# A change to a kernel

A Trainium2 kernel in Tile. Each change is traced through the code before it is run; then its result is given, and at the end why.

## The inputs

From the reference program:

~~~python
D_MODEL = 1024
BATCH = 1
SEQ = 512
DEPTH = 1
SB_HEADS = 16
SB_HEAD_DIM = 64
SB_WIDTH = SB_HEADS * SB_HEAD_DIM
RET_HEADS = 4
RET_QK_DIM = 256
RET_V_DIM = 2 * RET_QK_DIM
RET_QK_WIDTH = RET_HEADS * RET_QK_DIM
RET_V_WIDTH = RET_HEADS * RET_V_DIM
N_BRANCH = 2
BLOCK = 128
D_FF = -(-8 * D_MODEL // (3 * 256)) * 256
ROPE_BASE = 10000.0
EPS = 1e-6
N_MOD = 6
IN_SPLITS = (SB_WIDTH, 2 * SB_WIDTH, 3 * SB_WIDTH,
             3 * SB_WIDTH + RET_QK_WIDTH,
             3 * SB_WIDTH + 2 * RET_QK_WIDTH,
             3 * SB_WIDTH + 2 * RET_QK_WIDTH + RET_V_WIDTH,
             3 * SB_WIDTH + 2 * RET_QK_WIDTH + 2 * RET_V_WIDTH)
IN_WIDTH = 3 * SB_WIDTH + 2 * RET_QK_WIDTH + 2 * RET_V_WIDTH + N_BRANCH * D_MODEL
kernel_name = 'hybrid_stickbreaking_retention_block'
_drawn_inputs = setup_inputs
def setup_inputs(seed: int = 0) -> dict:
    key = jax.random.key(seed)
    ks = jax.random.split(key, 14)
    def nrm(k, shape, fan_in):
        return jax.random.normal(k, shape, jnp.float32) * (fan_in ** -0.5)
    x = jax.random.normal(ks[0], (BATCH, SEQ, D_MODEL), jnp.float32)
    c = jax.random.normal(ks[1], (BATCH, D_MODEL), jnp.float32)
    w_ada = nrm(ks[2], (DEPTH, D_MODEL, N_MOD * D_MODEL), D_MODEL)
    b_ada = 0.02 * jax.random.normal(ks[3], (DEPTH, N_MOD * D_MODEL), jnp.float32)
    g_norm1 = 1.0 + 0.02 * jax.random.normal(ks[4], (DEPTH, D_MODEL), jnp.float32)
    w_in = nrm(ks[5], (DEPTH, D_MODEL, IN_WIDTH), D_MODEL)
    b_branch = 0.02 * jax.random.normal(ks[6], (DEPTH, N_BRANCH * D_MODEL), jnp.float32)
    w_proj_sb = nrm(ks[7], (DEPTH, SB_WIDTH, D_MODEL), SB_WIDTH)
    w_proj_ret = nrm(ks[8], (DEPTH, RET_V_WIDTH, D_MODEL), RET_V_WIDTH)
    w_out = nrm(ks[9], (DEPTH, D_MODEL, D_MODEL), D_MODEL)
    g_norm2 = 1.0 + 0.02 * jax.random.normal(ks[10], (DEPTH, D_MODEL), jnp.float32)
    w_ffn_in = nrm(ks[11], (DEPTH, D_MODEL, 2 * D_FF), D_MODEL)
    w_ffn_out = nrm(ks[12], (DEPTH, D_FF, D_MODEL), D_FF)
    g_final = 1.0 + 0.02 * jax.random.normal(ks[13], (D_MODEL,), jnp.float32)
    return {'x': x, 'c': c, 'w_ada': w_ada, 'b_ada': b_ada, 'g_norm1': g_norm1,
            'w_in': w_in, 'b_branch': b_branch, 'w_proj_sb': w_proj_sb,
            'w_proj_ret': w_proj_ret, 'w_out': w_out, 'g_norm2': g_norm2,
            'w_ffn_in': w_ffn_in, 'w_ffn_out': w_ffn_out, 'g_final': g_final}
def setup_inputs(seed=0):
    import zlib
    import numpy as np
    out = dict(_drawn_inputs(seed))
    spreads = {}
    factors = {'g_norm1': 4.474, 'b_branch': 8.0, 'g_norm2': 4.448, 'g_final': 2.784}
    for name, (base, spread) in spreads.items():
        noise = np.random.default_rng([zlib.crc32(name.encode()), seed]).standard_normal(out[name].shape)
        drawn = base * np.exp(spread * noise) if base else spread * noise
        out[name] = jnp.asarray(drawn.astype(out[name].dtype))
    for name, factor in factors.items():
        out[name] = (out[name] * factor).astype(out[name].dtype)
    return out
~~~

## The kernel

This version passes the check below. Parts that the changes do not touch are left out, as marked.

~~~python
from contextlib import ExitStack
import numpy as np
import concourse.bacc as _bacc
import concourse.bass as bass
import concourse.tile as tile
from concourse import mybir
from concourse._compat import with_exitstack
from concourse.bass_utils import run_bass_kernel_spmd
F32 = mybir.dt.float32
F32R = mybir.dt.float32r
I32 = mybir.dt.int32
AF = mybir.ActivationFunctionType
# ... lines 13 to 15 left out
P = 128
D = 1024
S = 512
# ... lines 19 to 22 left out
RK = 256
# ... lines 24 to 27 left out
WCOLS = 1024
C_Q, C_K, C_V = 0, 1024, 2048
C_RQ, C_RK, C_RV, C_RG, C_BR = 3072, 4096, 5120, 7168, 9216
PE_SHIFT = (0,)
FF_CHUNKS = ((0, 1), (1, 2), (3, 2), (5, 2), (7, 2), (9, 2))
def weight_plan():
    plan = []
    def add(key, src, r0, nk, cols):
        plan.append((key, src, r0, nk, cols))
    def rng(a, n):
        return [(a, n)]
    for kt in range(KT):
        add(("start", kt), "w_in", kt * P, 1, [(C_RQ, 256), (C_RK, 256), (C_RV, 512)])
    groups = [(("vg", h), (C_RV + h * RV, C_RG + h * RV)) for h in range(1, RH)] + [("sv", (C_V, C_V + 512))]
    for name, cols in groups:
        for half in range(2):
            for c in range(2):
                for piece in range(2):
                    add((name, half, c, piece), "w_in", half * 512 + piece * 256, 2, rng(cols[c], 512))
    for p in range(8):
        add(("sq", p), "w_in", 0, 8, rng(C_Q + p * P, P))
        add(("sk", p), "w_in", 0, 8, rng(C_K + p * P, P))
    for h in range(RH):
        if h:
            for half in range(2):
                for c, at in enumerate((C_RQ, C_RK)):
                    add(("qk", h, half, c), "w_in", half * 512, 4, rng(at + h * RK, RK))
        else:
            for part in range(4):
                add(("rg", 0, part), "w_in", part * 256, 2, rng(C_RG, 512))
        for i in range(4):
# ... lines 59 to 65 stand in the diff
    for p in range(NF // 2):
        for half, c in ((0, 0), (0, 1), (1, 1), (1, 0)):
            add(("ff", p, half, c), "w_ffn_in", half * 512, 4, rng(c * DFF + p * 256, 256))
    for c, (p0, n) in enumerate(FF_CHUNKS):
        for i in range(4):
            add(("fo", c, i), "w_ffn_out", p0 * 256, 2 * n, rng(i * 256, 256))
    return plan
BUFS = dict(raw=3, araw=2, whi=4, wlo=4, h=8, q=8, v=4, s=8, qp=2, o=8, t=7, ps=4, z=3, av=1, sm=12)
PLAN = weight_plan()
WIDX = {e[0]: n for n, e in enumerate(PLAN)}
ADA = (
    [(j, 8 + j) for j in range(8)]
    + [(16 + 2 * i, 17 + 2 * i) for i in range(4)]
# ... lines 79 to 81 left out
SM_BADA, SM_G1, SM_G2, SM_GF, SM_BB, SM_C, SM_N = 0, 48, 56, 64, 72, 88, 96
GEO = ((0, 0, 0, 512), (1, 0, 128, 384), (2, 0, 256, 256), (2, 256, 384, 128))
# ... lines 84 to 87 left out
def kernel_body(
# ... lines 89 to 91 left out
    wp: bass.AP,
# ... lines 93 to 96 left out
):
    nc = tc.nc
    cpool = ctx.enter_context(tc.tile_pool(name="cpool", bufs=1))
    wpool = ctx.enter_context(tc.tile_pool(name="wpool", bufs=1))
    apool = ctx.enter_context(tc.tile_pool(name="apool", bufs=1))
    pspool = ctx.enter_context(tc.tile_pool(name="pspool", bufs=8, space=PSUM))
    dpool = ctx.enter_context(tc.tile_pool(name="dpool", bufs=1, space=DRAM))
    uid = [0]
    def nm(s):
        uid[0] += 1
        return f"{s}_{uid[0]}"
    def ps():
        return pspool.tile([P, S], F32, tag="ps", bufs=BUFS["ps"], name=nm("ps"))
    def psa():
        return pspool.tile([P, S], F32, tag="av", bufs=BUFS["av"], name=nm("av"))
    def psz():
        return pspool.tile([P, S], F32, tag="z", bufs=BUFS["z"], name=nm("z"))
    def pair(tag):
        return apool.tile([P, 2, S], F32R, tag=tag, bufs=BUFS[tag], name=nm(tag))
    def tmp():
        return apool.tile([P, S], F32, tag="t", bufs=BUFS["t"], name=nm("t"))
    def otile():
        return apool.tile([P, S], F32, tag="o", bufs=BUFS["o"], name=nm("o"))
    def small(n, dt=F32):
        return cpool.tile([P, n], dt, tag=f"sm{n}{dt}", bufs=BUFS["sm"], name=nm("sm"))
# ... lines 122 to 125 left out
    def table(src):
        t = wpool.tile([P, WCOLS], F32, tag="wlo", bufs=BUFS["wlo"], name=nm("table"))
        nc.sync.dma_start(t[:, : src.shape[1]], src)
        return t
    sm = cpool.tile([P, SM_N], F32, name="sm")
    cact = wpool.tile([P, D], F32, tag="whi", bufs=BUFS["whi"], name="cact")
    nc.sync.dma_start(sm, smalls)
    xpairs = [apool.tile([P, 2 * S], F32, tag="q", bufs=BUFS["q"], name=nm("x")) for _ in range(KT // 2)]
# ... lines 134 to 149 left out
    ccol, g1b = mod[:, 0:KT], mod[:, KT : 2 * KT]
    negones = cpool.tile([P, P], F32R, name="negones")
    nc.vector.tensor_scalar_mul(negones, ones, -1.0)
    def load_raw(src, n, tag="raw"):
        raw = wpool.tile([P, WCOLS], F32, tag=tag, bufs=BUFS[tag], name=nm(tag))
        nc.sync.dma_start(raw[:, :n], src[:, :n])
        return raw
    def split(dst_hi, dst_lo, src, scale=1.0, eng=None):
        nc.scalar.activation(dst_hi, src, AF.Copy, scale=scale)
        if isinstance(scale, float) and scale == 1.0:
            return (eng or nc.vector).tensor_sub(dst_lo, src, f(dst_hi))
        return nc.vector.scalar_tensor_tensor(
            dst_lo, src, scale, f(dst_hi), op0=ALU.mult, op1=ALU.subtract
# ... lines 163 to 169 stand in the diff
        n = nk * nc_cols
# ... lines 171 to 177 stand in the diff
        return nc.tensor.matmul(o, lhs, rhs, start=start, stop=stop, skip_group_check=True).ins
    def mm3(o, lh, ll, rh, rl, start, stop):
        mm(o, lh, rh, start, False)
        mm(o, lh, rl, False, False)
        mm(o, ll, rh, False, stop)
    def gemm(o, w, acts, start=True, stop=True, t0=0, t1=S, ks=None):
        hi, lo = w
        n = len(acts)
        for k in ks or range(n):
            a = acts[k]
            ah, al = a if isinstance(a, tuple) else (a[:, 0, :], a[:, 1, :])
            mm3(o, hi[:, k, :], lo[:, k, :], ah[:, t0:t1], al[:, t0:t1],
                start and k == 0, stop and k == n - 1)
            if k == 2 and due:
                due.pop()()
    def ada_raw(n, tag):
        raws = []
        for half in range(2):
            raw = (apool if tag == "s" else wpool).tile([P, D], F32, tag=tag, bufs=BUFS[tag], name=nm(tag))
            nc.sync.dma_start(raw, wada[2 * n + half])
            raws.append(raw)
        return raws
    def ada(n, raws):
        pair_cols = []
        for raw, c in zip(raws, ADA[n]):
            col = small(1)
            nc.vector.scalar_tensor_tensor(
                raw, raw, 1.0, cact, op0=ALU.mult, op1=ALU.mult, accum_out=col
            )
            nc.vector.tensor_add(mod[:, c : c + 1], col, sm[:, SM_BADA + c : SM_BADA + c + 1])
            pair_cols.append(mod[:, c : c + 1])
        return pair_cols
    def gain(scale, g):
        a = small(1)
        nc.vector.scalar_tensor_tensor(a, scale, 1.0, g, op0=ALU.add, op1=ALU.mult)
        return a
    def sumsq(x, acc, eng=None):
        sq = tmp()[:, : x.shape[-1]]
        nc.scalar.activation(sq, x, AF.Square)
        if acc is None:
            return sq
        (eng or nc.vector).tensor_add(acc, acc, sq)
        return acc
    def colsum(o, sq, first=True, last=True):
        for b in range(4):
            mm(o[:, b : b + 1], sq[:, b * P : (b + 1) * P], ones[:, 0:1],
               first and b == 0, last and b == 3)
    def rsqrt(v):
        y, t, w = (small(4)[:, : v.shape[-1]] for _ in range(3))
# ... lines 227 to 229 left out
        nc.vector.tensor_scalar(
            y.bitcast(I32), y.bitcast(I32), -1, 0x5F1FFFF9, op0=ALU.mult, op1=ALU.add
# ... lines 232 to 238 left out
        nc.vector.tensor_scalar(t, w, 0.375, -1.25, op0=ALU.mult, op1=ALU.add)
        nc.vector.tensor_mul(t, t, w)
        nc.vector.scalar_tensor_tensor(y, t, 1.875, y, op0=ALU.add, op1=ALU.mult)
        return y, -k
    def rsqrt_act(v):
        y, t, w = (small(4)[:, : v.shape[-1]] for _ in range(3))
# ... lines 245 to 248 left out
        nc.vector.scalar_tensor_tensor(y, t, 1.5, y, op0=ALU.add, op1=ALU.mult)
        return y, 1.0
    HALVES = (slice(0, 256), slice(256, 512))
    def rsqrt_rows(o, out):
        both = tmp()
        y, t = both[:, 0:256], both[:, 256:512]
        nc.scalar.activation(t, o, AF.Ln, scale=1.0 / D, bias=eps)
        nc.scalar.activation(y, t, AF.Exp, scale=-0.5)
        nc.vector.scalar_tensor_tensor(t, y, -0.5 / D, y, op0=ALU.mult, op1=ALU.mult)
        nc.vector.scalar_tensor_tensor(t, o, D * EPS, t, op0=ALU.add, op1=ALU.mult)
        nc.vector.scalar_tensor_tensor(out, t, 1.5, y, op0=ALU.add, op1=ALU.mult)
    def sigmoid_tables():
        return tc.keep_in_program_order(nc.scalar.preload_act_table_set("sigmoid_and_others"))
    def ln_exp_tables():
        return tc.keep_in_program_order(
            nc.scalar.preload_act_table_set("natural_log_exp_and_others")
        )
    last_diag = [None]
    def bcast(yc, o=None):
        y, cst = yc
        o = o or psz()
        for b in range(4):
            dg = cpool.tile([P, P], F32, tag="diag", bufs=3, name=nm("diag"))
# ... lines 272 to 276 left out
    def rms(o, n):
        v = small(4)
        nc.vector.tensor_scalar(v, o[:, 0:4], 1.0 / n, EPS, op0=ALU.mult, op1=ALU.add)
        return rsqrt_act(v)
    def modulated(x, r, a, sh):
        xn = tmp()
        nc.vector.tensor_mul(xn, x, r)
        nc.scalar.activation(xn, xn, AF.Identity, bias=sh, scale=a)
        h = pair("h")
        split(h[:, 0, :], h[:, 1, :], xn)
        return h
    def ada_load(n):
        res = {}
        for half in (1, 0) if n == 0 else (0, 1):
            raw = apool.tile([P, D], F32, tag="s", bufs=BUFS["s"], name=nm("sraw"))
            nc.sync.dma_start(raw, wada[2 * n + half])
            res[half] = raw
        return res
    def start_weight(kt):
        raw = load_raw(wp[WIDX[("start", kt)]], WCOLS)
        hi = wpool.tile([P, WCOLS], F32R, tag="whi", bufs=BUFS["whi"], name=nm("whi"))
        lo = wpool.tile([P, WCOLS], F32R, tag="wlo", bufs=BUFS["wlo"], name=nm("wlo"))
        return raw, hi, lo
    raws, wts = {}, {}
    for kt in range(2):
        raws[kt] = ada_load(kt)
        wts[kt] = start_weight(kt)
    nc.sync.dma_start(con[:, P:], consts[:, P:NCON])
    cols_, mods, ts, hs = {}, {}, {}, []
    def dot(n, half):
        col = small(1)
        raw = raws[n][half]
        nc.vector.scalar_tensor_tensor(
            raw, raw, 1.0, cact, op0=ALU.mult, op1=ALU.mult, accum_out=col
        )
        cols_[n, half] = col
    def dot_pe(n):
        o = ps()
# ... lines 315 to 318 left out
    def mod_shift(n):
        sh = shifts[:, n : n + 1] if n else small(1)
        b = SM_BADA + n
        nc.scalar.activation(sh, cols_[n, 0], AF.Identity, bias=sm[:, b : b + 1])
        mods[n, 0] = sh
    def mod_gain(n):
        a = small(1)
        nc.scalar.activation(a, cols_[n, 1], AF.Identity, bias=g1b[:, n : n + 1],
                             scale=sm[:, SM_G1 + n : SM_G1 + n + 1])
        mods[n, 1] = a
    def w_hi(n):
        raw, hi, _ = wts[n]
        nc.scalar.activation(hi, raw, AF.Copy)
    def w_lo(n):
        raw, hi, lo = wts[n]
# ... lines 334 to 340 left out
    def h_hi(n, hv=ALL):
        if n == len(hs):
            hs.append(pair("h"))
        nc.scalar.activation(hs[n][:, 0, hv], ts[n][:, hv], AF.Identity, bias=mods[n, 0])
    def h_lo(n):
        nc.vector.scalar_tensor_tensor(
            hs[n][:, 1, :], ts[n], mods[n, 0], f(hs[n][:, 0, :]), op0=ALU.add, op1=ALU.subtract
        )
    with tc.manual_schedule(engines={nc.vector.engine, nc.scalar.engine, nc.tensor.engine}):
        nc.scalar.preload_act_table_set("natural_log_exp_and_others")
        busy = ps()
        def keep_busy(n, busy=busy):
            for _ in range(n):
                mm(busy, negones, negones[:, 0:1].to_broadcast([P, S]), True, True)
        keep_busy(5)
        c = sm[:, SM_C : SM_C + KT]
        nc.scalar.activation(ccol, c, AF.Exp, scale=-1.0)
        nc.vector.tensor_scalar(ccol, ccol, 1.0, None, op0=ALU.add)
# ... lines 359 to 364 left out
        nc.vector.scalar_tensor_tensor(
            g1b, sm[:, SM_BADA + KT : SM_BADA + 2 * KT], 1.0, sm[:, SM_G1 : SM_G1 + KT],
            op0=ALU.add, op1=ALU.mult,
# ... lines 368 to 370 left out
        for j in range(KT):
# ... lines 372 to 380 left out
            elif j == 6:
                nc.scalar.activation(cact[:, S:], cb[1], AF.Copy)
        s0, s1 = (psz()[:, 0:256] for _ in range(2))
# ... lines 384 to 399 left out
        nc.scalar.activation(ts[0][:, h0], ts[0][:, h0], AF.Identity, bias=mods[0, 0])
        rsqrt_rows(s1, r1[:, h1])
        h_t(0, h1)
        nc.scalar.activation(ts[0][:, h1], ts[0][:, h1], AF.Identity, bias=mods[0, 0])
        hs.append(pair("h"))
        w_hi(1)
        qk_ps = [ps() for _ in range(3)] + [psa()]
        v_ps = [ps()] + [psz() for _ in range(3)]
# ... lines 408 to 413 left out
        for kt in range(KT):
            nx = kt + 1
# ... lines 416 to 418 left out
            if kt and nx < KT and nx not in PE_SHIFT:
                dot(nx, 0)
            if kt:
                h_lo(kt)
            raw, hi, lo = wts[kt]
            ah, al = hs[kt][:, 0, :], hs[kt][:, 1, :]
            z = kt == KT - 1
            if kt == 0:
# ... lines 427 to 429 left out
            elif z:
# ... lines 431 to 447 left out
            if kt == 5:
                nc.scalar.activation(hs[0][:, 0, :], ts[0], AF.Copy)
            elif z:
                nc.vector.tensor_sub(hs[0][:, 1, :], ts[0], f(hs[0][:, 0, :]))
# ... lines 452 to 464 left out
    def sb_qk_store(p, qp, kp):
        qhl, khl = pair("qp"), pair("qp")
        split(qhl[:, 0, :], qhl[:, 1, :], qp, 0.125)
        split(khl[:, 0, :], khl[:, 1, :], kp)
        kt_ = pair("q")
        for hf in range(2):
            r = slice(hf * HD, hf * HD + HD)
            qt = pair("q")
            nc.sync.dma_start(f(qt[0:HD]), f(qhl[r]))
            nc.sync.dma_start(f(qt[HD:P]), f(qhl[r]))
            nc.sync.dma_start(f(kt_[0:HD, hf, :]), f(khl[r, 0, :]))
            nc.sync.dma_start(f(kt_[HD:P, hf, :]), f(khl[r, 1, :]))
            sbq[2 * p + hf] = qt
            sbk[2 * p + hf] = kt_[:, hf, :]
    def sb_qk(p):
        qp, kp = ps(), ps()
        gemm(qp, weight(("sq", p)), hs)
        gemm(kp, weight(("sk", p)), hs)
        low = last_low[0]
# ... lines 484 to 490 left out
    def sticks():
        sets = []
        for _ in range(2):
            big, rest = [raw_quarter("s") for _ in range(2)], tmp()
# ... lines 495 to 500 left out
    def sb_front(h):
        q, k = sbq[h], sbk[h]
        z = [psz(), psz(), psz()]
        for i, bank, c, _ in reversed(SEG):
# ... lines 505 to 509 left out
        for segs in ((3,), (2, 0), (1,)):
            for (t4, t1), scale in (((n4, n1), -1.0), ((b4, b1), 1.0)):
                for i, bank, c, at in (SEG[i] for i in segs):
                    w = (i + 1) * P - 1
                    t = t1 if i == 1 else t4
                    nc.scalar.activation(t[:, at : at + w], z[bank][:, c : c + w], AF.Sigmoid, scale=scale)
# ... lines 516 to 521 left out
    def sb_turn(n4, n1, b4, b1):
        at = [ps(), ps(), psa()]
        for i, _, _, a in reversed(SEG):
# ... lines 525 to 530 left out
        for bank in (1,0,2):
            w = TBANKW[bank]
            avs[bank] = hl = pair("s")
            ins = split(hl[:, 0, :w], hl[:, 1, :w], at[bank][:, :w])
        return avs, ins
    def sb_out(h, avs):
        vt = sbv[h // 4]
        o = psa()
        r, hf = (h % 4) // 2, h % 2
        for j in (3, 1, 0, 2):
            bank, c = TGEO[j]
            w = S - j * P
            v = vt[j // 2][:, j % 2, r * 256 + hf * P : r * 256 + hf * P + P]
# ... lines 544 to 546 left out
        nc.scalar.activation(u, o, AF.Copy)
# ... lines 548 to 556 left out
    def rotary(p1, p2):
        res = []
        for c1, c2, op in ((cosT, sinT, ALU.subtract), (sinT, cosT, ALU.add)):
            m1, m2 = tmp(), tmp()
            nc.vector.tensor_mul(m1, p1, c1)
            nc.vector.tensor_mul(m2, p2, c2)
            nc.vector.tensor_tensor(m1, m1, m2, op=op)
            hl = pair("q")
            split(hl[:, 0, :], hl[:, 1, :], m1)
            res.append(hl)
        return res
    def tok_proj_wide(banks, ws):
        for part, key in enumerate(ws):
            hi, lo = weight(key)
            for k in range(2):
                h = hs[2 * part + k]
# ... lines 573 to 578 left out
    def ret_v(banks):
        vt = [pair("v") for _ in range(4)]
        for t, o in zip(vt, banks):
            split(t[:, 0, :], t[:, 1, :], o)
        return vt
    def ret_scores(h, qk):
        q1, q2, k1, k2 = qk
        z = [psz(), psz(), psz()]
        st = {}
        for j in (3, 2, 1, 0):
            bank, c, t0, w = GEO[j]
            js = slice(j * P, (j + 1) * P)
            for n, (q, k) in enumerate(((q1, k1), (q2, k2))):
                mm3(z[bank][:, c : c + w], k[:, 0, js], k[:, 1, js], q[:, 0, t0:S], q[:, 1, t0:S],
                    n == 0 and j != 2, n == 1)
        for j in (3, 2, 1, 0):
            bank, c, t0, w = GEO[j]
            if bank not in st:
                st[bank] = pair("s")
            hl = st[bank]
            split(hl[:, 0, c : c + w], hl[:, 1, c : c + w], z[bank][:, c : c + w],
                  gk[:, h * 4 + j : h * 4 + j + 1])
        for bank, c, _, _ in reversed(GEO):
            causal(st[bank], c)
        return st
    def ret_scale(h, ssq):
        v = small(4)
        nc.vector.tensor_mul(v, ssq, gq2[:, h * 4 : h * 4 + 4])
        nc.vector.tensor_scalar(v, v, 1.0, EPS, op0=ALU.mult, op1=ALU.add)
# ... lines 608 to 610 left out
    def ret_out(h, st, vt):
        banks = [psz(), psz(), psz(), psa()]
        ssq = small(4)
        for b, o in enumerate(banks):
            for j in range(b + 1):
                bank, c, t0, _ = GEO[j]
                at = c + b * P - t0
                x, y = (st[bank][:, i, at : at + P] for i in range(2))
                mm(o, x, vt[j][:, 0, :], j == 0, False)
                mm(o, x, vt[j][:, 1, :], False, False)
                mm(o, y, vt[j][:, 0, :], False, j == b)
            nc.scalar.activation(tmp(), o, AF.Square, accum_out=ssq[:, b : b + 1])
        return banks, ret_scale(h, ssq)
    def ret_silu(h):
        banks = [ps() for _ in range(4)]
        tok_proj_wide(banks, [("rg", h, part) for part in range(4)])
        sgs = []
        for o in banks:
            sg = tmp()
            nc.scalar.activation(sg, o, AF.Silu)
            sgs.append(sg)
        return sgs
    def ret_gate(h, banks, y, sgs, between=lambda: None):
        for b, (o, sg) in enumerate(zip(banks, sgs)):
            nc.vector.scalar_tensor_tensor(sg, o, y[:, b : b + 1], sg, op0=ALU.mult, op1=ALU.mult)
        ys = []
        for e, o in enumerate((psz(), psz(), psz(), psa())):
            for b, sg in enumerate(sgs):
                nc.tensor.transpose(o[:, b * P : (b + 1) * P], sg[:, e * P : (e + 1) * P], ident)
            hl = pair("s")
# ... lines 641 to 648 stand in the diff
    vspill = dpool.tile([8, P, 2, S], F32, name="vspill")
    def ret_proj(h, ys, before=lambda i: None):
        for i in range(4):
            before(i)
            hi, lo = weight(("pr", h, i))
            for c in range(2):
                o = ps()
                gemm(o, (hi[:, :, c * P : (c + 1) * P], lo[:, :, c * P : (c + 1) * P]), ys)
                t = otile()
                nc.scalar.activation(t, o, AF.Copy)
                if h == 0:
                    nc.sync.dma_start(spill[2 * i + c], t)
                else:
# ... lines 662 to 668 stand in the diff
        return g, two[:, S:]
    def ret_mix(d):
        g, r = gate(8 + d)
        nc.sync.dma_start(r, spill[d])
        late_mixes.append((d, g, r))
    late_mixes = []
    def ret_mixed():
        while late_mixes:
# ... lines 677 to 684 stand in the diff
        n = later.pop(0)
        return n, ada_raw(n, tag)
    def ada_after(ins, loaded=None):
        with tc.issue_after(ins.ins):
            n, raws = loaded or ada_early()
            sh, sc = ada(n, raws)
            if 12 <= n < 20:
                j = n - 12
                gains2.append((gain(sc, sm[:, SM_G2 + j : SM_G2 + j + 1]), sh))
    def quarter(tag):
        return pair(tag).rearrange("p a b -> p (a b)")
    def tiles(t):
        return t.rearrange("p (k c) -> p k c", k=4)
    def raw_quarter(tag):
        return apool.tile([P, 2 * S], F32, tag=tag, bufs=BUFS[tag], name=nm(tag))
    def wtile(tag):
        if tag in ("s", "h", "q", "v"):
            return quarter(tag)
        return wpool.tile([P, WCOLS], F32R, tag=tag, bufs=BUFS[tag], name=nm(tag))
    def low_dma(src, hi, lo):
        nc.scalar.activation(lo, f(hi), AF.Copy, scale=-1.0)
        nc.gpsimd.dma_start(lo, src.bitcast(F32R), accum_op=ALU.add)
        return hi, lo
    def split_dma(src, hi, lo):
        return low_dma(src, high(src, hi), lo)
    def high(t, hi):
        nc.scalar.activation(hi, t, AF.Copy)
        return hi
    def low(t, hi, lo):
        last_low[0] = nc.vector.tensor_sub(lo, t, f(hi))
        return hi, lo
    def sv_acts():
        def part_of(lo, kh, th):
            return [hs[4 * kh + k][:, lo, th * 256 : th * 256 + 256] for k in range(4)]
        acts = {}
        for key, kh, th in (("A11", 0, 0), ("A12", 1, 0), ("A22", 1, 1)):
            acts[key] = part_of(0, kh, th), part_of(1, kh, th)
# ... lines 722 to 725 left out
        def parts(t, tag):
            n = 2 if tag == "o" else 4
            his, los = [], []
            for k in range(0, 4, n):
                hi, lo = (
                    apool.tile([P, n * 256], F32R, tag=tag, bufs=BUFS[tag], name=nm(tag)) for _ in range(2)
                )
                src = t[:, k * 256 : (k + n) * 256]
                nc.scalar.activation(hi, src, AF.Copy)
# ... lines 735 to 746 left out
        yield acts
        t, s3 = raw_quarter("s"), raw_quarter("s")
        both = cpool.tile([P, 4], F32, name="both")
        nc.vector.tensor_add(both, shifts[:, 0:4], shifts[:, 4:8])
        s_sum(t, a21, [both[:, k : k + 1] for k in range(4)], a22, ALU.add, ALU.add)
        yield
        acts["S1"] = parts(t, "q")
        s_sum(t, t, low_k, a11, ALU.subtract, ALU.subtract)
        yield
        acts["S2"] = parts(t, "q")
        yield
        for k in range(4):
            nc.vector.tensor_sub(s3[:, k * 256 : k * 256 + 256], a11[k][0], a21[k][0])
        yield
        acts["S3"] = parts(s3, "qp")
        s_sum(t, a12, high_k, t, ALU.add, ALU.subtract)
        yield
        acts["S4"] = parts(t, "o")
        yield
    def sv_raw(name, half, c, piece, tag):
        if tag == "s":
            r = raw_quarter(tag)
        else:
            r = wpool.tile([P, WCOLS], F32, tag=tag, bufs=BUFS[tag], name=nm(tag))
        nc.sync.dma_start(r, wp[WIDX[name, half, c, piece]])
        return r
    def sv_parts(raw, dma=False, tags=("whi", "wlo")):
        hi, lo = wtile(tags[0]), wtile(tags[1])
        return split_dma(raw, hi, lo) if dma else low(raw, high(raw, hi), lo)
    def sv_product(key, pieces, banks=None):
        ah, al = sacts[key]
        first = banks is None
        banks = banks or [ps(), ps()]
        for n, (hi, lo) in enumerate(pieces):
            for k in range(2):
                wh, wl = (t[:, k * 512 : k * 512 + 512] for t in (hi, lo))
                for b, o in enumerate(banks):
                    c = slice(b * P, b * P + P)
                    x, y = ah[2 * n + k][:, c], al[2 * n + k][:, c]
                    mm(o, x, wh, first and n == 0 and k == 0, False)
# ... lines 787 to 790 left out
    def sv_store(n, hc, srcs):
        for g in range(2):
            vt = vts[2 * hc + g, n] = pair("v" if hc == 0 else "s")
            for b in range(2):
                t4 = vt[:, b, :].rearrange("p (r s d) -> p r s d", r=2, s=4)
                src = srcs[b][:, g * 256 : g * 256 + 256].rearrange("p (r s d) -> p r s d", r=2, s=2)
                split(t4[:, :, 0:4:3, :], t4[:, :, 1:3, :], src)
            if hc:
                nc.sync.dma_start(vspill[2 * g + n], f(vt))
    rvts, rsgs = {}, {}
    def rv_store(n, hc, srcs):
        for b in range(2):
# ... lines 803 to 806 left out
            else:
                vt = rvts[2 * n + b] = pair("v")
                split(vt[:, 0, :], vt[:, 1, :], srcs[b])
    PI = range(2)
    def sub(a, b, out):
        for x, y, o in zip(a, b, out):
            nc.vector.tensor_sub(o, x, y)
    def seven(name, h, gate, store, scores=lambda: None, outs=lambda: None, first=False, early=3):
        w1, b11, b12, b22 = [], [], [], []
        def ahead(i):
            if i == 0 and not b11:
                b11.extend(sv_raw(name, 0, 0, n, "s") for n in PI)
                b12.extend(sv_raw(name, 0, 1, n, "araw") for n in PI)
            elif i == 1 and not w1:
# ... lines 821 to 827 stand in the diff
                nc.scalar.activation(t, o, AF.Copy)
            return us
        if first:
            ahead(0)
            ahead(1)
            x = sv_product("A11", w1)
# ... lines 834 to 839 stand in the diff
            x = sv_product("A11", w1)
        z = copied(x, [ps() for _ in PI])
        w2 = [sv_parts(r) for r in b21]
        loaded = [ada_early("s") for _ in range(early)]
        w6 = [sv_parts(t) for t in b22]
        sub(b21, b22, b21)
        store(0, 0, sv_product("A12", w2, x))
        w5 = [sv_parts(t) for t in b11]
        for two in loaded:
            ada_after(last_low[0], two)
        sv_product("S2", w6, z)
        u2 = copied(z, [tmp() for _ in PI])
        w7 = [sv_parts(t) for t in b12]
        v = sv_product("S1", w5)
        b22 = [sv_raw(name, 1, 1, n, "s") for n in PI]
        w4 = [sv_parts(t) for t in b21]
        sv_product("S3", w7, z)
        c22 = copied(z, [tmp() for _ in PI])
        scores()
        for t, o in zip(c22, v):
            nc.vector.tensor_add(t, t, o)
        store(1, 1, c22)
        w3 = [sv_parts(t) for t in b22]
        store(1, 0, sv_product("A22", w4, z))
        outs()
        for t, o in zip(u2, sv_product("S4", w3, v)):
            nc.vector.tensor_add(t, t, o)
        store(0, 1, u2)
    def quarter_product(key, w, o, first=False):
        hi, lo = (tiles(t) for t in w)
        ah, al = sacts[key]
        for i in PI:
            c, oc = slice(i * P, i * P + P), o[:, i * 256 : i * 256 + 256]
# ... lines 873 to 887 stand in the diff
        nc.vector.tensor_sub(b11, b12, b11)
        w5 = sv_parts(b11)
        nc.vector.tensor_sub(b12, b22, b12)
        w3 = sv_parts(b22)
        nc.vector.tensor_sub(b22, b22, b11)
        x, z, v = ps(), ps(), ps()
        quarter_product("A11", w1, x, True)
# ... lines 895 to 923 stand in the diff
    sgs = ret_silu(0)
    steps = sv_acts()
    sacts = next(steps)
    for _ in steps:
        pass
    outs = ret_out(0, st, vt)
    for h in range(3):
        ys = []
# ... lines 932 to 946 stand in the diff
    def sb_v(g):
        sbv[g] = [pair("v") for _ in PI]
# ... lines 949 to 955 stand in the diff
            fn(d)
    for p in PI:
# ... lines 958 to 965 stand in the diff
            ins = act_table
            if h:
                if h % 8 == 1 and h > 8:
                    sb_v(2)
                    sb_v(3)
                avs, ins = sb_turn(*fronts.pop(h - 1))
            if h < 16:
                fronts[h] = sb_front(h)
                sb_scan(*fronts[h])
            with tc.issue_after(ins.ins):
                sb_sums()
                ret_mixed()
            if h:
                if h % 2:
                    o_sb[h // 2] = otile()
                due.append(lambda: sb_out(h - 1, avs))
    for h in range(17):
# ... lines 983 to 998 stand in the diff
        split(hl[:, 0, :], hl[:, 1, :], o_sb[j])
        acts.append(hl)
    ms = []
    for d in range(8):
        o = ps()
        gemm(o, weight(("ps", d)), acts)
# ... lines 1005 to 1010 stand in the diff
        ins = split(hl[:, 0, :], hl[:, 1, :], t)
# ... lines 1012 to 1017 stand in the diff
            c = half.start + b * P
            mm(o[:, b : b + 1], sq[:, c : c + P], ones[:, 0:1], b == 0, b == 1)
        return o
    def half_scale(o, then=lambda: None):
        v = small(4)[:, 0:2]
        nc.vector.tensor_scalar(v, o[:, 0:2], 1.0 / D, EPS, op0=ALU.mult, op1=ALU.add)
        then()
        y, cst = rsqrt_act(v)
        dgs = []
        for b in range(2):
            dg = cpool.tile([P, P], F32, tag="diag", bufs=3, name=nm("diag"))
            nc.vector.tensor_scalar(dg, ident, y[:, b : b + 1], cst, op0=ALU.mult, op1=ALU.mult)
# ... lines 1030 to 1036 left out
    def half_rms(sq, half):
        return half_bcast(half_scale(half_colsum(sq, half)))
    x1 = [None] * 8
    def residual(d, o, gcol, hv=slice(0, S)):
        return nc.vector.scalar_tensor_tensor(
            x1[d][:, hv], o[:, hv], mod[:, gcol + d : gcol + d + 1], x1[d][:, hv],
            op0=ALU.mult, op1=ALU.add,
# ... lines 1044 to 1050 left out
    def high7(key, src, tags):
        acts7[key] = two = [quarter(t) for t in tags]
        for n, t in enumerate(two):
            ins = nc.scalar.activation(
                parted(t)[:, :, 0, :], src[:, n * S : n * S + S].rearrange("p (k c) -> p k c", k=2), AF.Copy
            )
        return ins.ins
    def low7(key, src, halves=(0, 1)):
        for n in halves:
            t = parted(acts7[key][n])
            ins = nc.vector.tensor_sub(
                t[:, :, 1, :], src[:, n * S : n * S + S].rearrange("p (k c) -> p k c", k=2), f(t[:, :, 0, :])
            )
        return ins.ins
    def act7(key, k):
        t = acts7[key][k // 2]
# ... lines 1067 to 1071 left out
    def load_ff(p, half, c, tag):
        if tag in ("h", "q"):
            r = raw_quarter(tag)
            nc.sync.dma_start(r, wp[WIDX["ff", p, half, c]])
            return r
        r = wpool.tile([P, WCOLS], F32, tag=tag, bufs=BUFS[tag], name=nm(tag))
        nc.sync.dma_start(r, wp[WIDX["ff", p, half, c]])
        return r
    SUM = {5: ((0, 1), (0, 0)), 6: ((1, 1), 5), 4: ((1, 0), 6), 7: ((1, 1), (0, 1))}
    def load_raws(p, quarters):
        raw = raws_of.setdefault(p, {})
        for q in quarters:
            if q not in raw:
                raw[q] = load_ff(p, *q, "araw" if q[1] else "raw")
    def sums(p, **tags):
        raw, t = raws_of[p], sums_of.setdefault(p, {})
        for key, tag in tags.items():
            n = int(key[1])
            a, b = SUM[n]
            t[n] = raw_quarter(tag)
            ins = nc.vector.tensor_sub(t[n], raw[a], t[b] if b in t else raw[b])
        return ins.ins
    def prepare(p, n, tags=None):
        if n < 3:
# ... lines 1096 to 1098 left out
            w = (low(raw, high(raw, hi), lo) if p >= WIDE and n in LOWD else
                 low_dma(wp[WIDX["ff", p, n - 1, 0]], high(raw, hi), lo))
        elif n == 3:
            raw = raws_of[p][1, 1] if p >= WIDE else load_ff(p, 1, 1, "raw")
            w = low(raw, high(raw, wtile("whi")), wtile("wlo"))
        else:
            t = sums_of[p][n]
            w = low(t, high(t, wtile("whi")), wtile("wlo"))
        ready[p, n] = w
    def prepare_item(it):
        if it[0] == "out":
            _, c, i, j = it
# ... lines 1111 to 1116 left out
        elif p > 1 and n == 7:
            sums(p, t7="h")
        elif n == 4 and 4 not in sums_of[p]:
# ... lines 1120 to 1123 left out
        elif n == 2 and 6 in sums_of.get(p, {}):
            sums(p, t4="h")
    SEVEN = {1: "A11", 2: "A12", 3: "S4", 4: "A22", 5: "S1", 6: "S2", 7: "S3"}
    part = {}
    def product(p, n, o, first, last, at=None, then=None, late=None):
        hi, lo = (tiles(t) for t in ready.pop((p, n)))
        ah, al, _ = zip(*(act7(SEVEN[n], k) for k in range(4)))
        early = ((hi, ah), (lo, ah)) if late == "a" else ((hi, ah), (hi, al))
        rest = (hi, al) if late == "a" else (lo, ah)
        for i in range(2):
            c = slice(i * P, (i + 1) * P)
            for k in range(4):
# ... lines 1136 to 1138 left out
                a, z = first and i == 0 and k == 0, last and i == 1 and k == 3
                if late:
                    for n_, (w, x) in enumerate(early):
# ... lines 1142 to 1144 left out
        if late:
            w, x = rest
            for i in range(2):
                c = slice(i * P, (i + 1) * P)
                for k in range(4):
                    ins = mm(o[:, i * 256 : (i + 1) * 256], w[:, k, c], x[k],
                             False, last and i == 1 and k == 3)
            return ins
    def wide_product(p, n, banks, first, last):
        hi, lo = (tiles(t) for t in ready.pop((p, n)))
        for i, o in enumerate(banks):
            c = slice(i * P, (i + 1) * P)
            for k in range(4):
                mm(o, hi[:, k, c], act7(SEVEN[n], k)[2], first and k == 0, False)
# ... lines 1159 to 1162 left out
    def both_sums(banks, t=None):
        t = t or tmp()
        for i, o in enumerate(banks):
            c = t[:, i * 256 : i * 256 + 256]
            nc.scalar.activation(c, o[:, 0:256], AF.Copy)
# ... lines 1168 to 1176 left out
    def run_wide(p, n):
        d = part.setdefault(p, {})
        alone = "s0" in d
        if n == (6 if alone else 1):
            d["z"] = [ps(), ps()]
        elif n == 5:
            d["v"] = [ps(), ps()]
        elif n == 2:
# ... lines 1185 to 1190 left out
        elif n == 5:
            d["p5"] = both_sums(banks)
        elif n == 6:
            d["u2"] = added(banks)
        elif n == 2:
            s0 = both_added(d["p1"], banks)
            nc.scalar.activation(s0, s0, AF.Silu)
        elif n == 7:
            u3 = added(banks)
            nc.vector.tensor_add(d["p5"], d["p5"], u3)
        elif n == 3:
            both_added(d["u2"], banks)
            nc.vector.tensor_mul(d["u2"], d["u2"], d["s0" if alone else "p1"])
        elif n == 4:
            c21 = added(banks)
            nc.scalar.activation(c21, c21, AF.Silu)
            nc.vector.tensor_mul(c21, c21, d["p5"])
            store_act(p, d["u2"], c21)
    def store_act(p, *halves):
        tag = "h" if chunk_of[p] % 2 else "s"
        hi, lo = pair(tag), pair(tag)
        for hv, t in zip(HALVES, halves):
            split(hi[:, :, hv], lo[:, :, hv], t.rearrange("p (a b) -> p a b", a=2))
        ff_acts[chunk_of[p]] += [(hi[:, i, :], lo[:, i, :]) for i in range(2)]
        del part[p]
    def run_product(p, n):
# ... lines 1217 to 1219 left out
        if n in (1, 4):
            d["xy"[n > 1]] = ps()
        elif n in (5, 6, 7):
# ... lines 1223 to 1225 left out
    def take_out(p, n):
        d = part[p]
        if n == 1:
            d["p1"] = tmp()
            nc.scalar.activation(d["p1"], d["x"], AF.Copy)
        elif n == 2:
            d["s0"] = tmp()
            nc.scalar.activation(d["s0"], d["x"], AF.Silu)
        elif n == 6:
            d["u2"] = tmp()
            nc.vector.tensor_add(d["u2"], d["z"], d["p1"])
        elif n == 5:
            d["c22"] = tmp()
            nc.scalar.activation(d["c22"], d["v"], AF.Copy)
        elif n == 7:
# ... lines 1241 to 1243 left out
        elif n == 4:
            nc.vector.tensor_add(d["u3"], d["y"], d["u3"])
            nc.scalar.activation(d["u3"], d["u3"], AF.Silu)
        elif n == 3:
# ... lines 1248 to 1251 left out
    def out_weight(c, i):
        idx = WIDX["fo", c, i]
        nk = PLAN[idx][3]
        n = nk * 256
        raw = load_raw(wp[idx], n)[:, :n]
        hi, lo = wtile("whi")[:, :n], wtile("wlo")[:, :n]
        split(hi, lo, raw)
# ... lines 1259 to 1262 left out
    def run_out(c, i, j):
        o = psa() if j else psz()
        gemm(o, ready["out", c, i].pop(0), ff_acts[c])
# ... lines 1266 to 1271 left out
    outs = []
    for c, (p0, n) in enumerate(FF_CHUNKS):
        for p in range(p0, p0 + n):
            wide = p >= WIDE
            kept = 2 if c == NC - 1 else 0
            for m in (1, 5, 6, 2, 7, 3, 4) if wide else (1, 6, 5, 7, 2, 4, 3):
                if (p, m) not in FIRST:
                    work.append((p, m))
                    count = (m in (5, 2, 3, 4,)) if wide else 2 * (m in (5, 4))
                    while count and len(outs) > kept:
                        work.append(outs.pop(0))
                        count -= 1
        work += outs
        outs = [("out", c, i, j) for i in range(4) for j in range(2)]
# ... lines 1286 to 1291 left out
    for d in range(4):
        o = ps()
        gemm(o, weight(("wo", d)), ms)
# ... lines 1295 to 1301 left out
        with tc.issue_after(last_sq.ins), tc.issue_after(res.ins):
# ... lines 1303 to 1305 left out
            elif d == 1:
# ... lines 1307 to 1309 left out
            elif d == 2:
# ... lines 1311 to 1313 left out
    banks = {d: ps() for d in tail}
    wts = {d: weight(("wo", d)) for d in tail}
    h0, h1 = HALVES
    with tc.manual_schedule(engines={nc.vector.engine, nc.scalar.engine, nc.tensor.engine}):
        def wo(d, hv, ks):
            gemm(banks[d][:, hv], wts[d], ms, t0=hv.start, t1=hv.stop, ks=ks)
# ... lines 1320 to 1325 left out
        def scaled(m, kh, ks, hv, r):
            for k in ks:
# ... lines 1328 to 1330 left out
                nc.scalar.activation(xn, xn, AF.Identity, bias=sh, scale=a)
# ... lines 1332 to 1344 left out
        m00, m01 = raw_quarter("s"), raw_quarter("s")
# ... lines 1346 to 1365 left out
        d0["x"], d0["x2"], d1["x"], d0["y"] = (ps() for _ in range(4))
        c1 = []
        product(0, 1, d0["x"], True, True, 7, lambda: c1.append(half_colsum(acc, h1)))
        first = load_ff(1, 1, 0, "raw")
        raws_of[1][1, 0] = first
        b_hi = high(first, wtile("whi"))
# ... lines 1372 to 1375 left out
        nc.scalar.activation(d0["p1"], d0["x"], AF.Copy)
        ready[1, 2] = low_dma(wp[WIDX["ff", 1, 1, 0]], b_hi, wtile("wlo"))
        k5 = high(t0[5], wtile("whi"))
        r1 = []
        product(0, 2, d0["x2"], True, True, 4, lambda: r1.append(half_bcast(g1)))
        m11, m10 = raw_quarter("h"), raw_quarter("h")
# ... lines 1382 to 1390 left out
        k1 = high(raws_of[2][0, 0], wtile("s"))
        s1, s2, s3, s4 = m11, raw_quarter("h"), m10, m01
# ... lines 1393 to 1399 left out
        nc.scalar.activation(d1["p1"], d1["x"], AF.Copy)
        product(0, 4, d0["y"], True, True, late="a")
        d1["x2"] = ps()
        product(1, 2, d1["x2"], True, True)
        d0["z"], d0["v"], d0["w"] = psz(), psz(), psz()
        product(0, 6, d0["z"], True, True, late="a")
        high7("S1", s1, ("qp", "q"))
        ready[2, 1] = low_dma(wp[WIDX["ff", 2, 0, 0]], k1, wtile("s"))
# ... lines 1408 to 1439 left out
        t1 = sums_of[1]
        k6 = high(t1[6], wtile("whi"))
# ... lines 1442 to 1446 left out
        held = sums(1, t4="h")
    def after_opening():
        hold = ExitStack()
        for ins in (held, held_act, held_pe):
# ... lines 1451 to 1508 left out
        def row_sums(o, sq, first=False, last=False):
# ... lines 1510 to 1556 left out
        for key in ((0, 1), (1, 0), (1, 1)):
# ... lines 1558 to 1578 left out
def host_constants():
    half = RK // 2
# ... lines 1581 to 1595 left out
def pack(arrs):
    wp = np.zeros((len(PLAN), P, WCOLS), np.float32)
    for n, (_, src, r0, nk, cols) in enumerate(PLAN):
# ... lines 1599 to 1623 left out
def kernel(**inputs):
    arrs = {k: np.asarray(v) for k, v in inputs.items()}
    ins = pack(arrs)
# ... lines 1627 to 1635 left out
    first, second = np.asarray(r.results[0]["out_0_dram"]).reshape(2, -1)
    return np.ascontiguousarray(np.concatenate([first.reshape(D, -1).T, second.reshape(-1, D)], 0))[None]
~~~

## The check

Each version is built for the chip and then run in the instruction-level simulator with its race detector on. The run must end, and the outputs must be finite and agree with the reference within bounds. A version can fail by a data race, a semaphore race, a deadlock, NaN or inf, wrong values, a read of memory that it has not written, or a refusal by the build. The simulator fills memory that was never written with NaN and refuses most reads of bytes that still belong to an earlier tile. Tile gives a tile its slot at its first write; tiles of one tag take their slots in the order in which the code first writes them, while other ready work may be reordered; a deadlock over slots is found when the kernel is built. The race detector takes semaphore waits and drains, with what follows from them, as order. Queue order serves between TensorE's matmuls and transposes, except in the row-tile case below; on another engine it does not order a compute instruction's write after an earlier compute instruction's read, whatever the distance. It also counts as data races, when nothing orders them, two engines on one PSUM bank and 32-partition quadrant, reads included; two matmuls from different row tiles of one tiling mode into one bank and quadrant; and two Pool instructions in which different Q7 cores both read or both write the same 16 partitions, the cores being counted from each operand's start partition. A wait on an engine's compute instruction covers its earlier compute instructions. Most reads of SBUF or PSUM bytes last written under another tensor's name are refused, padding included.

## Change 1, to the kernel above

~~~diff
--- before.py
+++ after.py
@@ -59,7 +59,11 @@
             add(("pr", h, i), "w_proj_ret", h * RV, 4, rng(i * 256, 256))
     for i in range(8):
         add(("ps", i), "w_proj_sb", 0, 8, rng(i * P, P))
-    for i in range(16):
+    for g in range(2):
+        for half in range(2):
+            for c in range(2):
+                add(("gates", g, half, c), "w_in", half * 512, 4, rng(C_BR + g * 512 + c * 256, 256))
+    for i in range(8, 16):
         add(("br", i), "w_in", 0, 8, rng(C_BR + i * P, P))
     for i in range(8):
         add(("wo", i), "w_out", 0, 8, rng(i * P, P))
@@ -163,7 +167,7 @@
         )
     last_low = [None]
     due = []
-    def weight(key, eng=None):
+    def weight(key, adding=False):
         idx = WIDX[key]
         _, _, _, nk, cols = PLAN[idx]
         nc_cols = sum(n for _, n in cols)
@@ -171,7 +175,11 @@
         raw = load_raw(wp[idx], n)
         hi = wpool.tile([P, WCOLS], F32R, tag="whi", bufs=BUFS["whi"], name=nm("whi"))
         lo = wpool.tile([P, WCOLS], F32R, tag="wlo", bufs=BUFS["wlo"], name=nm("wlo"))
-        last_low[0] = split(hi[:, :n], lo[:, :n], raw[:, :n], eng=eng)
+        if adding:
+            nc.scalar.activation(hi[:, :n], raw[:, :n], AF.Copy)
+            low_dma(wp[idx][:, :n], hi[:, :n], lo[:, :n])
+        else:
+            last_low[0] = split(hi[:, :n], lo[:, :n], raw[:, :n])
         v = lambda t: t[:, :n].rearrange("p (k c) -> p k c", k=nk)
         return v(hi), v(lo)
     def mm(o, lhs, rhs, start, stop):
@@ -641,8 +649,6 @@
             ins = split(hl[:, 0, :], hl[:, 1, :], o)
             ys.append(hl)
             between()
-        for _ in range(1 if h == 0 else 0):
-            ada_after(ins)
         return ys
     spill = dpool.tile([8, P, S], F32, name="spill")
     gspill = dpool.tile([8, P, S], F32, name="gspill")
@@ -662,7 +668,7 @@
                     nc.gpsimd.dma_start(spill[2 * i + c], t, accum_op=ALU.add)
     def gate(i):
         o = ps()
-        gemm(o, weight(("br", i)), hs)
+        gemm(o, weight(("br", i), True), hs)
         two = wpool.tile([P, WCOLS], F32, tag="araw", bufs=BUFS["araw"], name=nm("g"))
         g = two[:, :S]
         nc.scalar.activation(g, o, AF.Sigmoid, bias=sm[:, SM_BB + i : SM_BB + i + 1])
@@ -677,8 +683,6 @@
             d, g, r = late_mixes.pop()
             nc.vector.tensor_mul(g, g, r)
             nc.sync.dma_start(spill[d], g)
-    def sb_mix(d):
-        nc.sync.dma_start(gspill[d], gate(d)[0])
     gains2 = []
     later = list(range(8, 24))
     def ada_early(tag="araw"):
@@ -821,7 +825,7 @@
                 w1.extend(sv_parts(r, False, ("whi", "wlo") if first else "vv") for r in b11)
             elif i == 2:
                 b22.extend(sv_raw(name, 1, 1, n, "s") for n in PI)
-            elif i == 3:
+            elif i == 3 and not first:
                 sub(b12, b11, b11)
         def copied(z, us):
             for t, o in zip(us, z):
@@ -834,6 +838,8 @@
         ys = gate()
         ret_proj(h, ys, ahead)
         b21 = [sv_raw(name, 1, 0, n, "raw") for n in PI]
+        if first:
+            sub(b12, b11, b11)
         sub(b22, b12, b12)
         sub(b22, b11, b22)
         if not first:
@@ -873,15 +879,20 @@
             for k in range(4):
                 mm3(oc, hi[:, k, c], lo[:, k, c], ah[k], al[k],
                     first and i == 0 and k == 0, i == 1 and k == 3)
-    def ret_qk(h, between):
+    def quarters(key, between, late, biases=(None, None)):
         def load(half, c, tag):
             r = wpool.tile([P, WCOLS], F32, tag=tag, bufs=BUFS[tag], name=nm(tag))
-            nc.sync.dma_start(r, wp[WIDX["qk", h, half, c]])
+            nc.sync.dma_start(r, wp[WIDX[(*key, half, c)]])
             return r
         def turned(t):
             return t.rearrange("p (f h c) -> p h f c", f=2, h=2)
         def as_two(o):
             return o.rearrange("p (f c) -> p f c", f=2)
+        def take(out, o, bias):
+            if bias is None:
+                return nc.scalar.activation(out, as_two(o), AF.Copy)
+            for f_ in PI:
+                nc.scalar.activation(out[:, f_], as_two(o)[:, f_], AF.Identity, bias=bias[f_])
         b11, b12 = (load(0, c, "araw") for c in PI)
         b21, b22 = (load(1, c, "raw") for c in PI)
         w1 = sv_parts(b11)
@@ -895,29 +906,40 @@
         nc.scalar.activation(z, x, AF.Copy)
         quarter_product("S1", w5, v, True)
         w6 = sv_parts(b22)
-        between()
+        if not late:
+            between()
         p5 = tmp()
         nc.scalar.activation(p5, v, AF.Copy)
         quarter_product("S2", w6, z)
         w7 = sv_parts(b12)
-        q, k = raw_quarter("s"), raw_quarter("s")
-        kt, qt = turned(k), turned(q)
-        nc.scalar.activation(kt[:, 0], as_two(z), AF.Copy)
+        out1, out2 = raw_quarter("s"), raw_quarter("s")
+        t1, t2 = turned(out1), turned(out2)
+        take(t2[:, 0], z, biases[1])
         quarter_product("S4", w3, v)
-        nc.vector.tensor_add(kt[:, 0], kt[:, 0], as_two(v))
+        nc.vector.tensor_add(t2[:, 0], t2[:, 0], as_two(v))
+        if late:
+            between()
         w2 = sv_parts(b21)
         nc.vector.tensor_sub(b21, b21, b22)
         quarter_product("S3", w7, z)
-        nc.scalar.activation(kt[:, 1], as_two(z), AF.Copy)
-        nc.vector.tensor_add(kt[:, 1], kt[:, 1], as_two(p5))
+        take(t2[:, 1], z, biases[1])
+        nc.vector.tensor_add(t2[:, 1], t2[:, 1], as_two(p5))
         w4 = sv_parts(b21)
         quarter_product("A12", w2, x)
-        nc.scalar.activation(qt[:, 0], as_two(x), AF.Copy)
-        k1, k2 = rotary(k[:, 0:S], k[:, S:])
+        take(t1[:, 0], x, biases[0])
+        yield out2
         quarter_product("A22", w4, z)
-        nc.scalar.activation(qt[:, 1], as_two(z), AF.Copy)
-        q1, q2 = rotary(q[:, 0:S], q[:, S:])
-        return q1, q2, k1, k2
+        take(t1[:, 1], z, biases[0])
+        yield out1
+    def ret_qk(h, between):
+        k, q = (rotary(t[:, 0:S], t[:, S:]) for t in quarters(("qk", h), between, h == 1))
+        return q + k
+    def early_gates(g):
+        col = SM_BB + 4 * g
+        biases = [[sm[:, col + 2 * c + f_ : col + 2 * c + f_ + 1] for f_ in PI] for c in PI]
+        for c, t in zip((1, 0), quarters(("gates", g), lambda: None, False, biases)):
+            d = 4 * g + 2 * c
+            nc.sync.dma_start(gspill[d : d + 2].rearrange("k p c -> p k c"), t.rearrange("p (k c) -> p k c", k=2))
     qk = rotary(*qk_ps[:2]) + rotary(*qk_ps[2:])
     vt = ret_v(v_ps)
     st = ret_scores(0, qk)
@@ -932,15 +954,17 @@
         qk = ret_qk(h + 1, lambda: ys.extend(ret_gate(h, *outs, sgs)))
         st, outs = {}, []
         vt = lambda: [rvts[b] for b in range(4)]
+        if h:
+            early_gates(h - 1)
         seven(("vg", h + 1), h, lambda: ys, rv_store, lambda: st.update(ret_scores(h + 1, qk)),
-              lambda: outs.extend(ret_out(h + 1, st, vt())))
+              lambda: outs.extend(ret_out(h + 1, st, vt())), early=3 if h else 1)
         sgs = [rsgs[b] for b in range(4)]
     table_load = []
     def last_gate():
         ys = ret_gate(3, *outs, sgs)
         table_load.append(sigmoid_tables())
         return ys
-    seven("sv", 3, last_gate, sv_store, first=True, early=1)
+    seven("sv", 3, last_gate, sv_store, first=True, early=2)
     act_table = table_load[0]
     diag = table(consts[:, NCON + 2 * S :])
     stick_sets = sticks()
@@ -949,7 +973,7 @@
         for n, vt in enumerate(sbv[g]):
             nc.sync.dma_start(f(vt), vspill[2 * (g - 2) + n])
     sbv.update({g: [vts[g, n] for n in PI] for g in PI})
-    mixes = [(ret_mix, d) for d in range(8)] + [(sb_mix, d) for d in range(8)]
+    mixes = [(ret_mix, d) for d in range(8)]
     def mix(n):
         for _ in range(n):
             fn, d = mixes.pop(0)
@@ -958,8 +982,6 @@
         low_ = sb_qk(p)
         for _ in range(1):
             ada_after(low_)
-        with tc.issue_after(act_table.ins):
-            mix(1)
     fronts = {}
     def heads(h):
         with tc.issue_after(act_table.ins):
@@ -983,16 +1005,17 @@
         heads(h)
         p = h // 2 + 2
         if p > 7:
-            mix((1, 2, 2, 1, 2)[h - 12])
+            mix(1)
+            if h == 16:
+                ret_mixed()
             if h == 16:
                 sb_sums()
-        elif h % 2:
+        elif h in (5, 9, 11):
             mix(1)
         else:
             low_ = sb_qk(p)
-            if h in (2,):
+            if h in (2, 4, 6):
                 ada_after(low_)
-    ln_exp_tables()
     acts = []
     for j in range(8):
         hl = pair("q" if j < 4 else "s")
@@ -1005,6 +1028,7 @@
         r, t = tmp(), tmp()
         nc.sync.dma_start(r, spill[d])
         nc.sync.dma_start(t, gspill[d])
+        nc.scalar.activation(t, t, AF.Sigmoid)
         nc.vector.tensor_mul(t, t, o)
         nc.vector.tensor_add(t, t, r)
         hl = pair("h")
@@ -1012,6 +1036,7 @@
         ms.append(hl)
         if later:
             ada_after(ins)
+    ln_exp_tables()
     def half_colsum(sq, half):
         o = psz()
         for b in range(2):
~~~

### Trace

1. Hunks in order:
- `weight_plan`: `("br", 0..7)` replaced by eight `("gates", g, half, c)` entries, 4 row tiles × 256 columns.
- `weight`: an `adding` path, with `lo` made by `low_dma`; tags raw, whi, wlo.
- `ret_gate`: one `ada_after` removed.
- `gate`: uses `adding`. `sb_mix` removed.
- `seven`: for `first`, `sub(b12, b11, b11)` moves after the b21 loads.
- `ret_qk` becomes a generator `quarters`, plus a wrapper and `early_gates` (writes `gspill`); tags s, t, araw, raw, whi, wlo, q (the wrapper's `rotary`) and three `ps` banks.
- Head loop: `early_gates(h - 1)`, `early` counts 1, 3, 3, then 2.
- `mixes` cut to 8, the two early `mix(1)` removed, the tail schedule rewritten, `ln_exp_tables()` moved, and a Sigmoid added in the `ms` loop.

2. Plan keys. A gates entry holds 4·256 = 1024 columns = `WCOLS`, the form `qk` already has. `gate` is now called only as `gate(8 + d)`, d = 0..7, so it needs `("br", 8..15)`, and `range(8, 16)` gives them. `WIDX[(*key, half, c)]` resolves for `("qk", h)` and `("gates", g)`. No stale key appears in print. Callers of `weight` with `eng` in left-out lines cannot be seen; every printed call is legal.

3. `adding`. hi is a ScalarE copy of raw. `low_dma` writes -hi into lo on ScalarE, then `nc.gpsimd.dma_start(lo, src.bitcast(F32R), accum_op=ALU.add)`. The Trainium skill says accumulation during DMA belongs to the GpSimd queue and that nothing holds the bytes between its read and write. Here the earlier write is a ScalarE instruction and the later reader a matmul, both on the tile `lo`, so Tile's tracked dependencies order all three. dtypes match, so there is no cast. `br` has n = 8·128 = 1024, all of it written. `last_low` is not set on this path, but `sb_qk` reads it just after its own `weight(("sk", p))`, which sets it.

4. Do the `ada` counts still drain `later` (8..23, 16 entries)? Before: 1 + 9 + 1 + 2 + 1 = 14, with 2 in the `ms` loop. After: sevens 1 + 3 + 3 + 2 = 9, `for p in PI` 2, h = 2, 4, 6 gives 3; 14 again, then 2. No pop from an empty list.

5. Tag s (8 slots) in the last `seven` with `early=2`: b11 2 and b22 2, with four ys until `ret_proj` ends: 8. Then the ada raws take 4, beside b11 and b22: 8. Other sevens ran with six ada tiles, the surplus waiting for b22's release by `w6`, which needs no s slot. No cycle.

6. The moved `sub`. Old order: b12-b11 into b11, then b22-b12 into b12, then b22-b11 into b22. The new order keeps it, since `if first` precedes both subs. b11's earlier reader, `w1`, ran in `ahead(1)`. b21 shares no tile with them. Values agree.

7. The generator. `k, q = (rotary(...) for t in quarters(...))` consumes `out2`, then `out1`, then the end. `out2` is the second column block, hence k; `q + k` gives q1, q2, k1, k2 as `ret_scores` unpacks. At `yield out2` both token halves `t2[:, 0]` and `t2[:, 1]` are written; `out1` is complete at its own yield. `zip((1, 0), gen)` stops after two, and nothing follows the last yield.

8. `late` for h == 1: `ret_gate(0)` is issued after the S4 add. `ys` is filled before `ret_qk` returns, and `outs` is rebound after. Tag t holds four sgs + p5 = 5 of 7; the rotary temporaries come once the sgs are released. PSUM: the quarters use three `ps`, while `ret_gate` uses z and av banks, so neither waits on the other for a slot. s: out2, four ys, out1, six in all, beside scratch that is finished. Closed.

9. Values of the early gates. `out[:, f_]` is [P, 256], as is `as_two(o)[:, f_]`; the bias is a [P, 1] column of `sm`. Each quadrant passes `take` once, and p5 and v are added without bias, so the bias enters once. Feature block: 4g + 2c + f, the same index as the bias column and as `gspill[d : d + 2]` with d = 4g + 2c. g = 0, 1 with c = 0, 1 fills 0..7, so every later `gspill[d]` read has a writer. The store's SBUF side `p (k c)` keeps partitions in dim 0. `sacts` exists before the loop; its A parts are slices of `hs`, the operand `gate` used, and its S parts are formed from `ts` and `shifts`.

10. Sigmoid and tables. The loaded t holds the biased pre-activation, and Sigmoid is applied before the multiply; formerly `gate` applied it. The Trainium skill says a function missing from the active set yields garbage. `ln_exp_tables()` now follows the loop, so the sigmoid set loaded in `last_gate` is still active; the loop's other printed ScalarE work is Copy in `split`.

11. Tail schedule. Mixes: h = 5, 9, 11 and h = 12..16 give 3 + 5 = 8, all of the list. Odd h = 1, 3, 7 now fall into `else`: p = 2, 3, 5, already done at h = 0, 2, 6. Does the repeat break anything? It recomputes the same products into new q tiles and rebinds `sbq[2p + hf]`. First readers are `sb_front(4)`, `(6)`, `(10)`, all later, so they see complete copies.

12. q slots (8) with repeats. p = 0, 1 take 6; p = 2 makes 9, its last waiting on head 0's q, already consumed by `heads(0)`. The first p = 2 copies have no reader, so they release after their DMAs (`tmp()` squares in `ret_out` are likewise never read). Even with strict rotation, the third repeat tile at h = 1 waits on head 2's q, read by `sb_front(2)`, whose matmuls need z banks and no q slot. At h = 7 the last waits on head 8's q, read by `sb_front(8)`. The waits end.

13. `due`: each `heads(h)` with h > 0 appends one closure, and every h then runs a gemm (`sb_qk` or `mix`), which pops it at k == 2. At h = 16 `mix(1)` pops `sb_out(15)`. `late_mixes` drains in the next `heads`, and at 16 through the added `ret_mixed()`, before `ms` loads `spill`. Each araw gate tile is finished before the next ada pair asks for that tag.

14. Weighed up: the repeated `sb_qk` is wasted work, not a wrong result. The riskiest new access is the `ms` loop's read of `gspill`, closed by the `early_gates` store covering d = 0..7 and by DRAM tile tracking. Remaining doubt lies in slot pressure and unseen lines. The forecast is a pass.

Verdict before the run: it passes the check (chance of passing: 82 in 100).

### Result

The version passed the check.

## Why change 1 passed

A near version deadlocked:

~~~text
DeadlockException: Deadlock detected!
Tile s_934_4979 (needed by I-4980, InstActivation from kernel.py::162) is waiting for a slot of tag 's' of pool 'apool' (bufs=8); all of that tag's slots are held by s_741_3973, s_742_3974, s_744_3981, s_745_3982, s_923_4929, s_924_4932, s_925_4935, s_933_4976.
Tile av_944_5025 (needed by I-5026, InstMatmult from kernel.py::186) is waiting for a slot of tag 'av' of pool 'pspool' (bufs=1); all of that tag's slots are held by av_932_4965.
Tile v_1015_5405 (needed by I-5407, InstDMACopy from kernel.py::972) is waiting for a slot of tag 'v' of pool 'apool' (bufs=4); all of that tag's slots are held by v_1013_5401, v_1014_5402, v_703_3746, v_737_3928.
[cut]
~~~

From that version to this one:

~~~diff
--- before.py
+++ after.py
@@ -64,5 +64,5 @@
             for c in range(2):
                 add(("gates", g, half, c), "w_in", half * 512, 4, rng(C_BR + g * 512 + c * 256, 256))
-    for i in range(16):
+    for i in range(8, 16):
         add(("br", i), "w_in", 0, 8, rng(C_BR + i * P, P))
     for i in range(8):
@@ -955,4 +955,6 @@
         st, outs = {}, []
         vt = lambda: [rvts[b] for b in range(4)]
+        if h:
+            early_gates(h - 1)
         seven(("vg", h + 1), h, lambda: ys, rv_store, lambda: st.update(ret_scores(h + 1, qk)),
               lambda: outs.extend(ret_out(h + 1, st, vt())), early=3 if h else 1)
@@ -972,11 +974,5 @@
             nc.sync.dma_start(f(vt), vspill[2 * (g - 2) + n])
     sbv.update({g: [vts[g, n] for n in PI] for g in PI})
-    def sb_mix(d):
-        o = ps()
-        gemm(o, weight(("br", d)), hs)
-        g = wpool.tile([P, WCOLS], F32, tag="araw", bufs=BUFS["araw"], name=nm("g"))[:, :S]
-        nc.scalar.activation(g, o, AF.Identity, bias=sm[:, SM_BB + d : SM_BB + d + 1])
-        nc.sync.dma_start(gspill[d], g)
-    mixes = [(sb_mix, d) for d in range(8)] + [(ret_mix, d) for d in range(8)]
+    mixes = [(ret_mix, d) for d in range(8)]
     def mix(n):
         for _ in range(n):
@@ -984,5 +980,4 @@
             fn(d)
     for p in PI:
-        mix(1)
         low_ = sb_qk(p)
         for _ in range(1):
@@ -1011,9 +1006,11 @@
         p = h // 2 + 2
         if p > 7:
-            mix(2)
+            mix(1)
+            if h == 16:
+                ret_mixed()
             if h == 16:
                 sb_sums()
         elif h in (5, 9, 11):
-            mix(2) if h > 5 else mix(0)
+            mix(1)
         else:
             low_ = sb_qk(p)
~~~

The place most easily broken is the queue `due`. Each `heads(h)` with h > 0 appends `sb_out(h - 1, avs)`, and only a gemm runs it, through `if k == 2 and due:`. That gemm must come before the next `sb_turn`, by the code's own budget: tag s has 8 slots, `sticks` takes 4, and each `sb_turn` adds 3. Two sets of `avs` need 4 + 3 + 3 = 10.

In this version every trip has its gemm: `mix(1)` at h = 5, 9, 11 and 12 to 16, `sb_qk(p)` elsewhere.

The near version had `mix(2) if h > 5 else mix(0)`, so trip 5 ran none and `sb_out(4)` stayed queued. `heads(6)` then wrote the next `avs` first. The message fits: s_741, s_742, s_744 and s_745 are likely the stick sets, s_923, s_924 and s_925 the unread `avs`, s_933 the first new one, with s_934 waiting. av_944, likely an `sb_out` bank, waits behind av_932, likely `at[2]` of the turn whose split cannot finish. The v tile waits further down, likely in `sb_v`. The roles are inferred, since names show only the tags.

On a chip. No chip run of this version is shown, and a pass in the simulator leaves that open.

The trace in hindsight. Step 13 decided it: "every h then runs a gemm (sb_qk or mix), which pops it" is exactly what the near version lacked at h = 5. It did not count the s slots that make this necessary, 4 + 3 + 3 = 10 against 8, and step 14 named `gspill` as the riskiest access instead.

Step 3 is false in "dtypes match, so there is no cast": the Trainium skill's DMA page says a float32r destination always casts. The cast is allowed there because the DMA is issued from GpSimd.

Step 5 is loose in "b22's release by w6": `sub(b21, b22, b21)` reads b22 after w6, so the release follows that sub. The sub needs no s slot either, so the conclusion stands.

The counts in steps 4, 11 and 12 hold on recount. The result settles the doubts on slot pressure and the repeated `sb_qk`. Steps 10 and 12 lean partly on left-out lines of the stick-breaking code.

To carry over. When a schedule edit moves or drops work whose gemm also triggers queued callbacks, check that every trip still runs such a gemm before the next trip claims slots, and add up the slots held if one is missed.
